# A change to a kernel

A Trainium2 kernel in Tile. Each change is traced through the code before it is run; then its result is given, and at the end why.

## The inputs

From the reference program:

~~~python
D_MODEL = 1024
BATCH = 1
SEQ = 1024
DEPTH = 1
POOL_WINDOWS = (2, 4, 8, 16)
POOL_GROUPS = len(POOL_WINDOWS)
POOL_WIDTH = D_MODEL // 2
POOL_GROUP_DIM = POOL_WIDTH // POOL_GROUPS
HEAD_DIM = 64
N_Q_HEADS = D_MODEL // 128
N_KV_HEADS = 2
Q_PER_KV = N_Q_HEADS // N_KV_HEADS
ATTN_WIDTH = N_Q_HEADS * HEAD_DIM
KV_WIDTH = N_KV_HEADS * HEAD_DIM
WINDOW = 128
BLOCK = WINDOW
ROPE_THETA = 10000.0
N_BRANCHES = 2
IN_COLS = POOL_WIDTH + ATTN_WIDTH + 2 * KV_WIDTH + N_BRANCHES * D_MODEL
SPLITS = (POOL_WIDTH, POOL_WIDTH + ATTN_WIDTH, POOL_WIDTH + ATTN_WIDTH + KV_WIDTH,
          POOL_WIDTH + ATTN_WIDTH + 2 * KV_WIDTH)
N_GROUPS = 4
EXPERTS_PER_GROUP = 8
N_EXPERTS = N_GROUPS * EXPERTS_PER_GROUP
TOP_K = 2
D_EXPERT = D_MODEL // 2
MOE_BLOCK = 128
ALPHA = (2 * DEPTH) ** 0.25
BETA = (8 * DEPTH) ** -0.25
LN_EPS = 1e-5
kernel_name = "hybrid_pool_bandattn_hiermoe_encoder"
_drawn_inputs = setup_inputs
def setup_inputs(seed: int = 0) -> dict:
    key = jax.random.key(seed)
    ks = jax.random.split(key, 24)
    n = jax.random.normal
    f32 = jnp.float32
    C = POOL_GROUP_DIM
    return {
        "x": n(ks[0], (BATCH, SEQ, D_MODEL), f32),
        "w_in": n(ks[1], (DEPTH, D_MODEL, IN_COLS), f32) * D_MODEL ** -0.5,
        "b_in": 0.02 * n(ks[2], (DEPTH, IN_COLS), f32),
        "w_pool_mix": n(ks[3], (DEPTH, POOL_GROUPS, C, C), f32) * C ** -0.5,
        "b_pool_mix": 0.02 * n(ks[4], (DEPTH, POOL_GROUPS, C), f32),
        "pool_scale": 1.0 + 0.1 * n(ks[5], (DEPTH, POOL_WIDTH), f32),
        "attn_sink": 0.5 * n(ks[6], (DEPTH, N_Q_HEADS), f32),
        "w_pool_br": n(ks[7], (DEPTH, POOL_WIDTH, D_MODEL), f32) * POOL_WIDTH ** -0.5,
        "w_attn_br": n(ks[8], (DEPTH, ATTN_WIDTH, D_MODEL), f32) * ATTN_WIDTH ** -0.5,
        "w_o": n(ks[9], (DEPTH, D_MODEL, D_MODEL), f32) * D_MODEL ** -0.5 * BETA,
        "ln1_g": 1.0 + 0.02 * n(ks[10], (DEPTH, D_MODEL), f32),
        "ln1_b": 0.02 * n(ks[11], (DEPTH, D_MODEL), f32),
        "w_router_group": n(ks[12], (DEPTH, D_MODEL, N_GROUPS), f32) * D_MODEL ** -0.5,
        "b_router_group": 0.01 * n(ks[13], (DEPTH, N_GROUPS), f32),
        "w_router_expert": n(ks[14], (DEPTH, D_MODEL, N_EXPERTS), f32) * D_MODEL ** -0.5,
        "b_router_expert": 0.01 * n(ks[15], (DEPTH, N_EXPERTS), f32),
        "w_gate": n(ks[16], (DEPTH, N_EXPERTS, D_MODEL, D_EXPERT), f32) * D_MODEL ** -0.5,
        "w_up": n(ks[17], (DEPTH, N_EXPERTS, D_MODEL, D_EXPERT), f32) * D_MODEL ** -0.5,
        "w_down": n(ks[18], (DEPTH, N_EXPERTS, D_EXPERT, D_MODEL), f32) * D_EXPERT ** -0.5 * BETA,
        "ln2_g": 1.0 + 0.02 * n(ks[19], (DEPTH, D_MODEL), f32),
        "ln2_b": 0.02 * n(ks[20], (DEPTH, D_MODEL), f32),
    }
def setup_inputs(seed=0):
    import zlib
    import numpy as np
    out = dict(_drawn_inputs(seed))
    spreads = {}
    factors = {'b_in': 5.678,
     'b_pool_mix': 5.576,
     'attn_sink': 29.696,
     'b_router_group': 28.661,
     'b_router_expert': 23.646,
     'ln2_g': 8.05,
     'ln2_b': 8.368}
    for name, (base, spread) in spreads.items():
        noise = np.random.default_rng([zlib.crc32(name.encode()), seed]).standard_normal(out[name].shape)
        drawn = base * np.exp(spread * noise) if base else spread * noise
        out[name] = __import__('jax').numpy.asarray(drawn.astype(out[name].dtype))
    for name, factor in factors.items():
        out[name] = (out[name] * factor).astype(out[name].dtype)
    return out
~~~

## The kernel

This version passes the check below. Parts that the changes do not touch are left out, as marked.

~~~python
import math
from contextlib import ExitStack
import numpy as np
import concourse.bass as bass
import concourse.tile as tile
from concourse import mybir
from concourse.bass import ds
from concourse._compat import with_exitstack
F32 = mybir.dt.float32
F32R = mybir.dt.float32r
BF = mybir.dt.bfloat16
I32 = mybir.dt.int32
# ... lines 13 to 15 left out
PSUM = bass.MemoryType.PSUM
DRAM = bass.MemoryType.DRAM
S = 1024
D = 1024
NT = S // 128
KT = D // 128
HD = 64
# ... lines 23 to 26 left out
NE = 32
DE = 512
ALPHA = 2.0 ** 0.25
EPS = 1e-5
OVF_MAX = 40
FIXED = 4
NV = NE - FIXED
CAP_UNIT = 8
CAPS = [128] * 5 + [112, 104, 104, 96, 96, 88, 80, 80] + [72] * 4 + [64] * 10 + [32]
# ... lines 36 to 47 left out
):
# ... lines 49 to 53 left out
    w_pool_br, w_attn_br, w_o, ln1_g, ln1_b, ln2_g, ln2_b = (
# ... lines 55 to 57 left out
    act, dve, pe, pool, sp = nc.scalar, nc.vector, nc.tensor, nc.gpsimd, nc.sync
    const = ctx.enter_context(tc.tile_pool(name="const", bufs=1))
    big = ctx.enter_context(tc.tile_pool(name="big", bufs=NBIG))
    dram = ctx.enter_context(tc.tile_pool(name="dram", bufs=1, space=DRAM))
    ctx.enter_context(tc.manual_schedule())
    def bigtile(shape, dt, name):
        return big.tile(shape, dt, name=name, tag="b")
    def bcast(ap, n, parts=128):
        return bass.AP(tensor=ap.tensor, offset=ap.offset, ap=[[0, parts], [1, n]])
    x1d = dram.tile([S + 128, D], F32, name="x1d")
    accd = dram.tile([S + 128, D], F32, name="accd")
    tabd = dram.tile([RANKS * NE, 2], I32, name="tabd")
    ident = const.tile([128, 128], F32, name="ident")
# ... lines 71 to 79 left out
        pe.matmul(ps, lh, rh, start=first, stop=False)
        pe.matmul(ps, lh, rl, start=False, stop=False)
        pe.matmul(ps, ll, rh, start=False, stop=last)
    HALF = [slice(0, 512), slice(512, 1024)]
# ... lines 84 to 88 left out
    attc = pa.enter_context(tc.tile_pool(name="attc", bufs=1, reuse_waits="tile"))
    attp = pa.enter_context(tc.tile_pool(name="attw", bufs=1, reuse_waits="tile"))
    pap = pa.enter_context(tc.tile_pool(name="pap", bufs=1, space=PSUM, reuse_waits="tile"))
# ... lines 92 to 117 left out
    XP = {}
    def x_turn(i, kk):
        tag, bufs = (("s", 2), (f"pT{i % 2}", 1))[kk]
        XP[i, kk] = pap.tile([128, 4, 128], F32, name="xT", tag=tag, bufs=bufs)
# ... lines 122 to 124 left out
    def x_split(i, kk):
        sl = slice(i * 128, (i + 1) * 128)
# ... lines 127 to 132 left out
        for kk in range(2):
# ... lines 134 to 146 left out
        ps = pap.tile([128, 256], F32, name="kvp", tag="mt"[i % 2])
# ... lines 148 to 167 left out
        ps = pap.tile([128, 2, NKV, 128], F32, name="kTp", tag="o")
# ... lines 169 to 173 left out
    def wkv_split(q, eng=dve):
        sl = slice(2 * q, 2 * q + 2)
# ... lines 176 to 178 left out
    for kk in range(2):
# ... lines 180 to 213 left out
        ps = pap.tile([128, 4, 128], F32, name="qTp", tag="t")
# ... lines 215 to 218 left out
    SC, PR, ST, PT, OP, RS = {}, {}, {}, {}, {}, {}
    def krange(b):
        return max(b - 1, 0), min(b + 1, NT - 1)
    def score(n):
# ... lines 223 to 226 left out
        ps = pap.tile([128, 384], F32, name="sc", tag="s", bufs=2)
# ... lines 228 to 235 left out
            ST[b] = attp.tile([128, 4, NH], F32, name="st", bufs=3)
        st = ST[b]
# ... lines 238 to 241 left out
    def exps(n):
# ... lines 243 to 245 left out
        ps, st = SC[n], ST[b]
        p = attp.tile([128, 384], F32, name="p", bufs=2)
        act.activation(p[:, :nk * 128], ps[:, :nk * 128], AF.Exp, bias=st[:, 1, h:h + 1],
                       scale=HD ** -0.5, accum_out=st[:, 2, h:h + 1])
# ... lines 250 to 254 left out
        for kt in range(k1 - k0 + 1):
# ... lines 256 to 275 left out
    def pv(b, kv, kt):
# ... lines 277 to 281 left out
        st = vS[:, k0 + kt, kv].rearrange("p a d -> p (a d)")
# ... lines 283 to 290 left out
    def norm_a(b):
        st = ST[b]
        dve.tensor_add(st[:, 3, :], sinkb, st[:, 1, :])
        act.activation(st[:, 3, :], st[:, 3, :], AF.Exp)
    def norm_b(b):
        st = ST[b]
# ... lines 297 to 318 left out
    def wq_split(h, part):
        if part == 0:
            wqh[h], wql[h] = [bigtile([128, 4, 512], F32R, f"wq{a}{h}") for a in "hl"]
        sl = slice(2 * part, 2 * part + 2)
# ... lines 323 to 333 left out
    def hl_part(key, q):
# ... lines 335 to 337 left out
        sl = slice(2 * q, 2 * q + 2)
# ... lines 339 to 341 left out
    def gate_fill(n, k):
        if k == 0:
            if n == 0:
                graw[0] = bigtile([128, FILLS, 512], F32, "graw")
            GF[0] = pap.tile([128, 512], F32, name="gf", tag="m")
        c, half = divmod(n, 2)
        hl = WH["g", c]
        mm3(GF[0], (hl[:, 0, k, :], hl[:, 1, k, :]), xpair(k, HALF[half]), k == 0, k == KT - 1)
        if k == KT - 1:
            act.activation(graw[0][:, n, :], GF[0], AF.Identity, bias=bch[:, 12 + c:13 + c])
    def mask_setup():
        dve.tensor_copy(identb, ident)
        dve.tensor_copy(maskb, maskf)
        dve.tensor_scalar(nsinkb, sinkb, -1.0, None, op0=ALU.mult)
# ... lines 356 to 367 left out
    ORDER = {
        "T": [1.05, 1.15, 2.08, 2.48, 5.03, 5.05, 6.05, 7.15],
        "S": [-2.17, -0.94, -0.07, 1.12, 2.01, 2.37, 3.99, 5.04],
# ... lines 371 to 380 left out
        "gate": [-20.41, -17.84, -16.04, -15.58, -15.52],
# ... lines 382 to 384 left out
    def at(b, name, q, fn, *args):
        STEPS.append((NH * b + ORDER[name][q], len(STEPS), fn, args))
    def first(name, q, fn, *args):
        STEPS.append((NH * (FIRST[name][q] - 8.7), len(STEPS), fn, args))
    for i in range(NT):
        if i > 1:
            first("x", i, transpose_x, i)
        first("kv", i, kv_proj, i)
        first("kv_split", i, kv_split, i)
        first("k_turn", i, k_transpose, i)
    for q in range(4):
        first("wq", q, wq_split, q // 2, q % 2)
    for b in range(2):
        for k in range(KT):
            first(f"q{b}", k, q_proj, b, k)
    first("q0_split", 0, q_split, 0)
    for q in range(2):
        first("q0_turn", q, q_transpose, 0, q)
    first("misc", 0, mask_setup)
    first("misc", 1, o_tiles)
    for b in range(NT + FILLS):
        for k in range(KT):
            if b >= NT:
                at(b, "q", k, gate_fill, b - NT, k)
            elif b > 1:
# ... lines 410 to 412 left out
        if b >= NT:
            name = ("gate", "gate2")[b - NT]
# ... lines 415 to 422 left out
        for h in range(NH):
            n = b * NH + h
            at(b, "T", h, p_transpose, n)
            at(b, "S", h, score, n)
# ... lines 427 to 441 left out
    gp = pb.enter_context(tc.tile_pool(name="gp", bufs=1, reuse_waits="tile"))
    gpp = pb.enter_context(tc.tile_pool(name="gpp", bufs=2, space=PSUM, reuse_waits="tile"))
# ... lines 444 to 447 left out
    sp.dma_start(cnt, bass.AP(tensor=c_cnt.tensor, offset=c_cnt.offset, ap=[[0, 128], [1, 64]]))
# ... lines 449 to 464 left out
    def channels(key, half):
        ps = gpp.tile([128, 512], F32, name="gps", bufs=3)
        hl = WH[key]
        for k in range(KT):
            mm3(ps, (hl[:, 0, k, :], hl[:, 1, k, :]), xpair(k, HALF[half]), k == 0, k == KT - 1)
        return ps
    def branch(key, act_hi, act_lo, half):
        ps = gpp.tile([128, 512], F32, name="yps", bufs=3)
        hl = WH[key]
        for g in range(4):
            mm3(ps, (hl[:, 0, g, :], hl[:, 1, g, :]),
                (act_hi[g // 2][:, g % 2, HALF[half]], act_lo[g // 2][:, g % 2, HALF[half]]),
# ... lines 477 to 484 left out
    def pool_setup():
# ... lines 486 to 489 left out
        P["h"] = [bigtile([128, 2, S], F32R, f"ph{j}") for j in range(2)]
        P["l"] = [bigtile([128, 2, S], F32R, f"pl{j}") for j in range(2)]
    W2 = S + 16
    def pool_window(j):
# ... lines 494 to 497 left out
        for s in range(j + 1):
            dst = gp.tile([128, W2], F32, name="wsum", bufs=2)
            a, b_ = (1, 0) if s == 0 else (d // 2, d // 2)
            lo, hi = lo + a, hi - b_
            dve.tensor_add(dst[:, lo:hi], src[:, lo - a:hi - a], src[:, lo + b_:hi + b_])
            src = dst
            d *= 2
        pooled = gp.tile([128, S], F32, name="pooled")
        dve.scalar_tensor_tensor(pooled, src[:, 8:8 + S], 1.0 / w, u[:, 8:8 + S],
                                 op0=ALU.mult, op1=ALU.subtract)
        e = gp.tile([128, 16], F32, name="edge")
        for sl, c0, n in ((0, 0, w // 2), (8, S - w // 2 + 1, w // 2 - 1)):
            if n <= 0:
                continue
            dve.tensor_mul(e[:, sl:sl + n], src[:, 8 + c0:8 + c0 + n], cnt[:, j, sl:sl + n])
            dve.tensor_sub(pooled[:, c0:c0 + n], e[:, sl:sl + n], u[:, 8 + c0:8 + c0 + n])
        hl = bigtile([128, 2, S], F32R, "poolhl")
        split(hl[:, 0], hl[:, 1], pooled)
        P["pooled", j] = hl
    def pool_mix(j):
        hl, mix = P["pooled", j], WH["mix"]
        m = gp.tile([128, S], F32, name="pooled")
        for half in range(2):
            ps = gpp.tile([128, 512], F32, name="yps", bufs=3)
            mm3(ps, (mix[:, 0, j, :], mix[:, 1, j, :]), (hl[:, 0, HALF[half]], hl[:, 1, HALF[half]]),
                True, True)
            dve.tensor_scalar(m[:, HALF[half]], ps, pmb[:, 0, j:j + 1], pmb[:, 1, j:j + 1],
                              op0=ALU.add, op1=ALU.mult)
        split(P["h"][j // 2][:, j % 2], P["l"][j // 2][:, j % 2], m)
    SG = {}
    def project(s):
        kind, j = steps[s]
        last = s + 1 == len(steps)
        if kind == "u":
            dst = gp.tile([128, W2], F32, name="u")
            P["u", j] = dst
            pool.memset(dst[:, 0:8], 0.0)
            pool.memset(dst[:, 8 + S:], 0.0)
            dst, fn, bcol = dst[:, 8:8 + S], AF.Identity, j
        else:
            dst = gp.tile([128, S], F32, name="sig", bufs=2)
            fn, bcol = AF.Sigmoid, 4 + (8 if kind == "a" else 0) + j
            SG[s] = dst
        for half in range(2):
            if 2 * s + half < FILLS:
                act.activation(dst[:, HALF[half]], graw[0][:, 2 * s + half, :], fn)
            else:
                ps = channels(("g", s), half)
                act.activation(dst[:, HALF[half]], ps, fn, bias=bch[:, bcol:bcol + 1])
            if half == 0 and s:
# ... lines 548 to 554 left out
    def combine(s):
# ... lines 556 to 560 left out
        if s == 0:
            for q in range(4):
                mg[q] = bigtile([128, KT, 256], F32, f"mg{q}")
        for half in range(2):
            yps = branch(("b", s), oh if kind == "a" else P["h"], ol if kind == "a" else P["l"], half)
            if kind == "p":
                dve.tensor_mul(sig[:, HALF[half]], yps, sig[:, HALF[half]])
            for q in range(2):
                m = mg[2 * half + q][:, j, :]
                sq = sig[:, half * 512 + q * 256:half * 512 + (q + 1) * 256]
# ... lines 571 to 575 left out
    def load_wo(j):
        wo.append(bigtile([128, 2, D], F32, f"wo{j}"))
        sp.dma_start(wo[j], w_o[j * 256:(j + 1) * 256].rearrange("(k p) c -> p k c", p=128))
    def split_wo(j, eng=None):
        if j == len(woh):
            woh.append(bigtile([128, 2, D], F32R, f"woh{j}"))
            wol.append(bigtile([128, 2, D], F32R, f"wol{j}"))
            act.activation(woh[j], wo[j], AF.Copy)
        if eng != act:
            (eng or dve).tensor_sub(wol[j], wo[j], f(woh[j]))
    tri = const.tile([128, 2, 128], BF, name="tri")
    pay = const.tile([128, NT, 2, 2], I32, name="pay")
    ovc = const.tile([128, 8, NE], F32, name="ovc")
    ordc = const.tile([128, 3 * NV], F32, name="ordc")
    crow = const.tile([128, 1], F32, name="crow")
    ahot = const.tile([128, NT, NE], BF, name="ahot")
    def routing_setup():
        trif = bigtile([128, 2, 128], F32, "trif")
# ... lines 594 to 596 left out
        sp.dma_start(ovc.rearrange("p j e -> p (j e)"), bcast(c_ovf, 8 * NE))
        sp.dma_start(ordc, bcast(c_ord, 3 * NV))
        sp.dma_start(crow, c_row)
        tab0 = bigtile([128, RANKS * NE // 128, 2], I32, "tab0")
        sp.dma_start(tab0, c_tab)
        sp.dma_start(tabd.rearrange("(p n) c -> p n c", p=128), tab0)
        zt = bigtile([128, D], F32, "zt")
        pool.memset(zt, 0.0)
        sp.dma_start(x1d[S:S + 128], zt)
        sp.dma_start(accd[S:S + 128], zt)
# ... lines 607 to 630 left out
    def m_split(i, k0=0, k1=KT):
        if i not in MS:
            MS[i] = bigtile([128, 2, KT, 128], F32R, "mhl")
        hl = MS[i]
        src = mg[i // 2][:, k0:k1, (i % 2) * 128:(i % 2) * 128 + 128]
        act.activation(hl[:, 0, k0:k1], src, AF.Copy)
# ... lines 637 to 644 left out
    rp_ = pc.enter_context(tc.tile_pool(name="rp", bufs=1, reuse_waits="tile"))
    rpp = pc.enter_context(tc.tile_pool(name="rpp", bufs=2, space=PSUM, reuse_waits="tile"))
    ln_gb = rp_.tile([128, 2, D], F32, name="ln_gb")
    ln_g, ln_b = ln_gb[:, 0], ln_gb[:, 1]
    wr = rp_.tile([128, KT, 36], F32, name="wr")
# ... lines 650 to 652 left out
    sp.dma_start(br[:, 0:4], bcast(b_rg, 4))
    sp.dma_start(br[:, 4:36], bcast(b_re, 32))
    rc = rp_.tile([128, 48], F32, name="rc")
    sp.dma_start(rc, bass.AP(tensor=c_route.tensor, offset=c_route.offset, ap=[[0, 128], [1, 48]]))
    rev4, rev8 = rc[:, 0:4], rc[:, 4:12]
    gbT = rp_.tile([128, 2, KT], F32, name="gbT")
    sp.dma_start(gbT[:, 0], ln1_g.rearrange("(k p) -> p k", p=128))
    sp.dma_start(gbT[:, 1], ln1_b.rearrange("(k p) -> p k", p=128))
    sp.dma_start(ln_g, bcast(ln1_g, D))
    sp.dma_start(ln_b, bcast(ln1_b, D))
    eio = rp_.tile([1, NE], BF, name="eio")
    lgc = rp_.tile([128, 2, 36], F32, name="lgc")
    wg = rp_.tile([128, KT, 36], F32, name="wg")
    def logit_setup():
# ... lines 667 to 670 left out
        for c in (1, 0):
            dve.tensor_mul(wg, wr, gbT[:, c, :, None].to_broadcast([128, KT, 36]))
            dve.tensor_reduce(s2[:, c], wg.rearrange("p k c -> p c k"), axis=AX.X, op=ALU.add)
        ps = rpp.tile([128, 2, 36], F32, name="lgcp", tag="lp", bufs=1)
        pe.matmul(ps, ones, s2, start=True, stop=True)
        dve.tensor_copy(lgc[:, 0], ps[:, 0])
        dve.tensor_add(lgc[:, 1], ps[:, 1], br)
    def rstd_of(r, v, t):
        dve.tensor_scalar(v, v, EPS, 0.5, op0=ALU.add, op1=ALU.mult)
        ti = t.bitcast(I32)
        dve.tensor_scalar(ti, v.bitcast(I32), 1, None, op0=ALU.logical_shift_right)
        dve.tensor_scalar(r.bitcast(I32), ti, -1.0, float(0x5F3759DF - 0x400000 - 2 ** 31), op0=ALU.mult,
                          op1=ALU.add)
        for _ in range(3):
            dve.scalar_tensor_tensor(t, r, v, r, op0=ALU.mult, op1=ALU.mult)
            dve.scalar_tensor_tensor(r, t, 1.5, r, op0=ALU.subtract, op1=ALU.mult)
    XR, Z, X1 = {}, {}, {}
    def load_xr(i):
        XR[i] = rp_.tile([128, D], F32, name="xr", bufs=2)
        sp.dma_start(XR[i], x[i * 128:(i + 1) * 128])
    def out_proj(i, k0, k1):
# ... lines 692 to 694 left out
        for a, b in [(k0, k1)] if i == 0 else [(k, k + 1) for k in range(k0, k1)]:
            for half, k in [(half, k) for half in range(2) for k in range(a, b)]:
                mm3(Z[i][half], (hl[:, 0, k, :], hl[:, 1, k, :]),
                    (woh[k // 2][:, k % 2, HALF[half]], wol[k // 2][:, k % 2, HALF[half]]),
                    k == 0, k == KT - 1)
    def residual(i):
        r = rp_.tile([128, D], F32, name="r", bufs=3)
        st = rp_.tile([128, 2, 6], F32, name="bnst", bufs=2)
        for half in range(2):
            dve.scalar_tensor_tensor(r[:, HALF[half]], XR[i][:, HALF[half]], ALPHA, Z[i][half],
                                     op0=ALU.mult, op1=ALU.add)
        for half in range(2):
            dve.bn_stats(st[:, half, :], r[:, HALF[half]])
        mv = rp_.tile([128, 8], F32, name="mv", bufs=2)
        dve.bn_aggr(mv[:, 0:2], st)
        rstd_of(mv[:, 2:3], mv[:, 1:2], mv[:, 3:4])
        dve.scalar_tensor_tensor(mv[:, 4:5], mv[:, 0:1], -1.0, mv[:, 2:3], op0=ALU.mult, op1=ALU.mult)
        lt = rp_.tile([128, 36], F32, name="lt", bufs=2)
        dve.scalar_tensor_tensor(lt, lgc[:, 0], mv[:, 4:5], lgc[:, 1], op0=ALU.mult, op1=ALU.add)
        X1[i], MV1[i], LT[i] = r, mv, lt
    def norm1(i):
        x1, mv = X1[i], MV1[i]
        act.activation(x1, x1, AF.Identity, scale=mv[:, 2:3], bias=mv[:, 4:5])
        scale1(i, pool, slice(0, D))
    def scale1(i, eng, sl):
        x1 = X1[i]
        eng.tensor_mul(x1[:, sl], x1[:, sl], ln_g[:, sl])
        eng.tensor_add(x1[:, sl], x1[:, sl], ln_b[:, sl])
# ... lines 723 to 725 left out
    def scale_acc(i):
        ACC[i] = rp_.tile([128, D], F32, name="acc", bufs=1)
        act.activation(ACC[i], X1[i], AF.Copy, scale=ALPHA)
    def store_acc(i):
        sp.dma_start(accd[i * 128:(i + 1) * 128], ACC[i])
    MV1, LT, XT1, LP = {}, {}, {}, {}
    def r_transposed(i):
        XT1[i] = rp_.tile([128, KT, 128], F32, name="x1T")
        for kk in range(2):
            ps = rpp.tile([128, 4, 128], F32, name="x1Tp", bufs=2)
            for c in range(4):
                k = 4 * kk + c
                pe.transpose(ps[:, c, :], X1[i][:, k * 128:(k + 1) * 128], ident)
            act.activation(XT1[i][:, 4 * kk:4 * kk + 4, :], ps, AF.Copy)
    def logits(i):
        LP[i] = rpp.tile([128, 36], F32, name="lp", bufs=1)
        for k in range(KT):
            pe.matmul(LP[i], XT1[i][:, k, :], wg[:, k, :], start=(k == 0), stop=(k == KT - 1))
    RT = {}
    def route_a(i):
        lg = rp_.tile([128, 36], F32, name="lg")
        dve.scalar_tensor_tensor(lg, LP[i], MV1[i][:, 2:3], LT[i], op0=ALU.mult, op1=ALU.add)
# ... lines 748 to 754 left out
        def first(x, m, rev, scr, k, h):
            dve.scalar_tensor_tensor(scr, x, m, rev, op0=ALU.is_ge, op1=ALU.mult)
            dve.tensor_reduce(k, scr, axis=AX.X, op=ALU.max)
            dve.tensor_scalar(h, scr, k, None, op0=ALU.is_equal)
        dve.tensor_reduce(v[0], G, axis=AX.X, op=ALU.max)
        dve.tensor_scalar(v[7], v[0], -1.0, None, op0=ALU.mult)
        act.activation(ex, G, AF.Exp, bias=v[7], accum_out=v[2])
        first(G, v[0], rev4, c4, v[1], hg)
        em = rp_.tile([128, NG, EPG], F32, name="em")
        dve.tensor_mul(em, lg[:, 4:36].rearrange("p (g e) -> p g e", g=NG),
                       hg[:, :, None].to_broadcast([128, NG, EPG]))
        dve.tensor_reduce(sel, em.rearrange("p g e -> p e g"), axis=AX.X, op=ALU.add)
        dve.tensor_reduce(v[3], sel, axis=AX.X, op=ALU.max)
        first(sel, v[3], rev8, c8, v[4], hot[:, 0])
        dve.scalar_tensor_tensor(sel, hot[:, 0], -3.0e38, sel, op0=ALU.mult, op1=ALU.add)
        dve.tensor_reduce(v[5], sel, axis=AX.X, op=ALU.max)
        act.activation(v[8], v[3], AF.Exp, scale=-1.0, bias=v[5])
        first(sel, v[5], rev8, c8, v[6], hot[:, 1])
        a = rp_.tile([128, 2, NG, EPG], F32, name="ah", bufs=2)
        ash = [128, 2, NG, EPG]
        dve.tensor_mul(a, hg[:, None, :, None].to_broadcast(ash), hot[:, :, None, :].to_broadcast(ash))
        dve.scalar_tensor_tensor(v[9], v[8], 1.0, v[2], op0=ALU.add, op1=ALU.mult)
        av = a.rearrange("p c g e -> p c (g e)")
        dve.tensor_add(ahot[:, i, :], av[:, 0], av[:, 1])
        dve.reciprocal(v[9], v[9])
# ... lines 780 to 789 left out
    def route_b(i):
        rk, av = RT[i]
        idf = rp_.tile([128, 2], F32, name="idf")
        for c in range(2):
            dve.scalar_tensor_tensor(av[:, c], rk, 1.0, av[:, c], op0=ALU.mult, op1=ALU.mult,
                                     accum_out=idf[:, c:c + 1])
        idx = rp_.tile([128, 2], I32, name="idx", bufs=4)
        dve.tensor_copy(idx, idf)
        for c in range(2):
            pool.memset(spacer, 0.0)
            st = pool.indirect_dma_start(
                out=tabd, out_offset=bass.IndirectOffsetOnAxis(ap=idx[:, c:c + 1], axis=0),
                in_=pay[:, i, c, :], in_offset=None)
            for prev in SCAT:
                tc.declare_no_dep(st.ins, prev.ins, reason="each row has one writer")
            SCAT.append(st)
# ... lines 806 to 809 left out
    for q, r in enumerate(list(range(1, 7)) + [0] + list(range(7, WIDE))):
        if few and q % 3 != 2:
            order.append(few.pop(0))
        order.append(r)
    RANK = {FIXED + q: r for q, r in enumerate(order + few + [NV - 1])}
    TWICE = next(p for p in RANK if RANK[p] == 0)
    ROWS = {p: CAPS[RANK[p]] if p in RANK else 128 for p in range(NE)}
    ROWS["v"], ROWS["o"] = SECOND, 128
    EXP = {p: p for p in range(FIXED)}
    BLOCKS = []
    for p in range(NE):
        BLOCKS.append((p, p))
        if p == TWICE:
            BLOCKS.append(("v", p))
    SEQ, prev = [], None
    for b, p in BLOCKS:
        SEQ += [(b, p, c) for c in range(4)] + ([prev + (4,), prev + (5,)] if prev else [])
        prev = b, p
    SEQ += [prev + (4,), prev + (5,)]
    LOADS = []
    for b, p, c in SEQ:
        if (p, c) not in LOADS:
            LOADS.append((p, c))
    GA = 3
    ASIDE = {5: [("sg", 1, 1), ("h", 1, 1), ("xin", GA, 2)], 7: [("hT", 2, 2)] * 2, 11: [("y", 2, 2)] * 2}
# ... lines 835 to 837 left out
    W = {}
    CUTS = {k: 2 for k in LOADS[-4:]}
    def load_chunk(key, e, eng=sp, aside=None):
# ... lines 841 to 845 left out
        n = src.shape[1]
        W[key], k = [], 0
        if not aside:
            t, m = bigtile(list(src.shape), F32, "we"), n // CUTS.get(key, 1)
            W[key] = [(t[:, q:q + m], slice(q, q + m)) for q in range(0, n, m)]
        for tag, bufs, m in aside or []:
            W[key].append((mp.tile([128, m] + list(src.shape[2:]), F32, name=tag, bufs=bufs), slice(k, k + m)))
            k += m
        for t, sl in W[key]:
            eng.dma_start(t, src[:, sl, :])
    WS = {}
    def w_split(key, low=True, high=True):
        if high:
            WS[key] = [bigtile([128, 2, D] if key[1] > 3 else [128, 4, DE], F32R, "we" + a) for a in "hl"]
        hi, lo = WS[key]
        for raw, sl in W[key]:
            if high:
                act.activation(hi[:, sl], raw, AF.Copy)
            if low:
                dve.tensor_sub(lo[:, sl], raw, f(hi[:, sl]))
    loaded = [0]
    def load_to(n, eng=sp):
        while loaded[0] < min(n, len(LOADS)):
            key = LOADS[QUEUE[loaded[0]]]
            expert(key[0])
            load_chunk(key, EXP[key[0]], eng, ASIDE.get(QUEUE[loaded[0]]))
            loaded[0] += 1
    def expert(p):
        if p not in EXP:
            EXP[p] = nc.values_load(perm[0:1, RANK[p]:RANK[p] + 1], engines=[mybir.EngineType.SP], min_val=FIXED,
# ... lines 876 to 879 left out
    for i in range(NT):
# ... lines 881 to 899 left out
        out_proj(i, kb, KT)
# ... lines 901 to 919 left out
    tabv = tabd.rearrange("(r e) c -> r e c", e=NE)
# ... lines 921 to 923 left out
    for q in range(1, AHEAD):
        w_split(LOADS[q], low=False)
    slots = const.tile([128, FIXED, 2], I32, name="slots")
    sp.dma_start(slots, tabv[0:128, 0:FIXED, :])
# ... lines 928 to 932 left out
    cnf = const.tile([128, NE], F32, name="cnf")
    dve.tensor_copy(cnf, cn)
    perm = const.tile([128, NV], I32, name="perm")
    rk28 = const.tile([128, NV], F32, name="rk28")
    novi = const.tile([128, 1], I32, name="novi")
# ... lines 938 to 941 left out
    dve.tensor_tensor(osq, key[:, None, :].to_broadcast(sq), key[:, :, None].to_broadcast(sq), op=ALU.is_gt)
    dve.tensor_reduce(rk28, osq, axis=AX.X, op=ALU.add)
    dve.tensor_tensor(osq, rk28[:, None, :].to_broadcast(sq), ordc[:, 2 * NV:, None].to_broadcast(sq),
                      op=ALU.is_equal)
    dve.tensor_mul(osq, osq, ordc[:, None, NV:2 * NV].to_broadcast(sq))
    dve.tensor_reduce(key, osq, axis=AX.X, op=ALU.add)
# ... lines 948 to 951 left out
    mp = pd.enter_context(tc.tile_pool(name="mp", bufs=2, reuse_waits="tile"))
    mpp = pd.enter_context(tc.tile_pool(name="mpp", bufs=1, space=PSUM, reuse_waits="tile"))
    OV = {}
    def overflow_setup():
        rk = rk28
        cap = mp.tile([128, NE], F32, name="cap", bufs=1)
        pool.memset(cap[:, :FIXED], float(NE * ROWS[0]))
        pool.memset(cap[:, FIXED:], float(CAPS[-1] // CAP_UNIT))
        steps = [q for q, d in [(q, CAPS[q - 1] - CAPS[q]) for q in range(1, NV)] + [(1, ROWS["v"])]
                 for _ in range(d // CAP_UNIT)]
        for n, q in enumerate(steps):
            dve.scalar_tensor_tensor(cap[:, FIXED:], rk, float(q), cap[:, FIXED:], op0=ALU.is_lt, op1=ALU.add)
            if n % 3 == 2:
                yield
        dve.tensor_scalar(cap[:, FIXED:], cap[:, FIXED:], float(NE * CAP_UNIT), None, op0=ALU.mult)
        ct = mp.tile([128, NE], F32, name="ct", bufs=1)
        dve.tensor_add(ct, cnf, ovc[:, 0, :])
        sh = [128, 8, NE]
        yield
        dve.tensor_add(ovc, ovc, cap[:, None, :].to_broadcast(sh))
        yield
        val = mp.tile(sh, F32, name="val", bufs=1)
        dve.tensor_tensor(val, ovc, ct[:, None, :].to_broadcast(sh), op=ALU.is_lt)
        yield
        pos = mp.tile([128, 8 * NE], F32, name="pos", bufs=1)
        vflat = val.rearrange("p j e -> p (j e)")
        dve.tensor_tensor_scan(pos, vflat, vflat, 0.0, op0=ALU.add, op1=ALU.bypass)
        yield
        dve.tensor_copy(novi, pos[:, 8 * NE - 1:])
        dve.tensor_mul(pos, pos, vflat)
        ctr = mp.tile([128, 1], F32, name="ctr", bufs=1)
        pool.memset(ctr, 1.0)
        OV.update(pos=pos, val=vflat, ctr=ctr)
    def overflow_next():
        v = mp.tile([128, 1], F32, name="ov", bufs=1)
        e = mp.tile([128, 1], I32, name="oe", bufs=1)
        ix = mp.tile([128, 1], I32, name="oix", bufs=1)
        dve.scalar_tensor_tensor(OV["val"], OV["pos"], OV["ctr"], ovc.rearrange("p j e -> p (j e)"),
                                 op0=ALU.is_equal, op1=ALU.mult, accum_out=v)
        dve.tensor_scalar(OV["ctr"], OV["ctr"], 1.0, None, op0=ALU.add)
        dve.tensor_copy(e, v)
        dve.tensor_scalar(e, e, NE - 1, None, op0=ALU.bitwise_and)
        dve.tensor_scalar(v, v, crow, None, op0=ALU.add)
        dve.tensor_copy(ix, v)
        return e, ix
    XIN, XT, H, HT, IDX = {}, {}, {}, {}, {}
# ... lines 998 to 1017 stand in the diff
            return
        expert(p)
        r0, n = (128 if b == "v" else 0), ROWS[b]
        IDX[b] = mp.tile([128, 2], I32, name="psl", bufs=8)
        sp.dma_start(IDX[b][:n], tabv[r0:r0 + n, ds(EXP[p], 1), :].rearrange("r o c -> r (o c)"))
    def gather(b):
        n = ROWS[b]
        XIN[b] = mp.tile([128, D], F32, name="xin", bufs=GA)
        pool.indirect_dma_start(out=XIN[b][:n], out_offset=None, in_=x1d,
                                in_offset=bass.IndirectOffsetOnAxis(ap=IDX[b][:n, 0:1], axis=0))
    def x_transpose(b):
        n = ROWS[b]
        XT[b] = mp.tile([128, 2, KT, 128], F32R, name="xinT", bufs=1)
        for kk in range(2):
            ps = mpp.tile([128, 4, 128], F32, name="xtp", bufs=2)
            for c in range(4):
                k = 4 * kk + c
# ... lines 1035 to 1041 stand in the diff
    GU, YP, LOW, SGT = {}, {}, {}, {}
    def chunk(b, p, c):
        wh, wl = WS[p, c]
        n = ROWS[b]
        if c < 4:
            t = c // 2
            if c % 2 == 0:
                GU[b, t] = mpp.tile([128, DE], F32, name=("gate", "up")[t])
# ... lines 1050 to 1056 stand in the diff
        else:
            if c == 4:
                YP[b] = [mpp.tile([128, 512], F32, name="yp", bufs=2) for _ in range(2)]
            for k in range(2):
# ... lines 1061 to 1073 stand in the diff
        SGT[b] = mp.tile([128, DE], F32, name="sg", bufs=1)
        act.activation(SGT[b][:n], GU[b, 0][:n], AF.Silu)
    def hidden(b):
        n = ROWS[b]
        if few_rows(b):
            add_low(GU[b, 1], LOW[b, 1])
        else:
            gated(b)
        sg = SGT[b]
        H[b] = mp.tile([128, DE], F32, name="h", bufs=1)
        dve.tensor_mul(H[b][:n], GU[b, 1][:n], sg[:n])
    def h_transpose(b):
        n = ROWS[b]
        ps = mpp.tile([128, 4, 128], F32, name="htp")
        for c in range(4):
# ... lines 1089 to 1095 stand in the diff
    def low_y(b):
        LOW[b, "y"] = mp.tile([64, D], F32R, name="lowy", tag="y", bufs=2)
        for half in range(2):
            take_low(LOW[b, "y"][:, HALF[half]], YP[b][half])
# ... lines 1100 to 1116 stand in the diff
        place(*BLOCKS[q])
        gather(BLOCKS[q][0])
    load_to(L4, pool)
    x_transpose(0)
    w_split(LOADS[2], high=False)
    load_to(NBIG + len(ASIDE) - AHEAD, pool)
    NB = len(BLOCKS)
    ORD = {b: q for q, (b, p) in enumerate(BLOCKS)}
    for q in range(2, FIXED):
        place(*BLOCKS[q])
    last = {}
    for t, (b, p, c) in enumerate(SEQ):
        last[LOADS.index((p, c))] = t
    def unsplit(n):
        return sum(k >= n for k in ASIDE)
    SPLIT, room, q = [], [], 0
    for t, (b, p, c) in enumerate(SEQ):
        q = max(q, LOADS.index((p, c)))
        SPLIT.append(min(q + AHEAD + 1, len(LOADS) - (t < len(SEQ) - 2)))
        n = SPLIT[t - 1] if t else AHEAD
        room.append(NBIG - 2 * sum(last[k] >= t for k in range(SPLIT[t])) + n + unsplit(n))
    split_ = [AHEAD]
    def run_ahead(t):
        while split_[0] < SPLIT[t]:
            w_split(LOADS[split_[0]])
            split_[0] += 1
        n = SPLIT[t - 1] if t else AHEAD
        load_to(min([room[t] + SPLIT[t] + unsplit(SPLIT[t]) - n - unsplit(n)] + room[t + 1:] +
                    [max(SPLIT[t] + NEAR, FULL)]))
    waiting, pieces = [], overflow_setup()
    for t, (b, p, c) in enumerate(SEQ):
        if c not in LATE:
            run_ahead(t)
        chunk(b, p, c)
        if waiting and c == 1:
            add_y(waiting[0])
            finish(waiting.pop())
        o = ORD[b]
        nxt = [u[0] for u in BLOCKS[o + 1:o + 1 + GA]] + [None] * GA
        if few_rows(b):
            if c in (1, 3):
                low_part(b, c // 2)
            if c == 3:
                add_low(GU[b, 0], LOW[b, 0])
                gated(b)
        if c == 3:
            if not few_rows(b):
                hidden(b)
            if nxt[0] is not None:
                x_transpose(nxt[0])
            if few_rows(b):
                hidden(b)
        if c == 4 and nxt[0] is not None:
            h_transpose(nxt[0])
        if t == 5:
            h_transpose(0)
        if t == 2:
            for q in range(2, GA):
# ... lines 1175 to 1200 stand in the diff
        ev = nc.values_load(e[0:1, 0:1], engines=[mybir.EngineType.SP], min_val=0, max_val=NE - 1)
        for c in range(6):
            load_chunk(("o", c), ev)
        IDX["o"] = mp.tile([128, 2], I32, name="psl", bufs=8)
        pool.indirect_dma_start(out=IDX["o"], out_offset=None, in_=tabd,
                                in_offset=bass.IndirectOffsetOnAxis(ap=ix, axis=0))
        gather("o")
        x_transpose("o")
        for c in range(4):
            w_split(("o", c))
            chunk("o", "o", c)
        hidden("o")
        h_transpose("o")
        for c in (4, 5):
# ... lines 1215 to 1279 stand in the diff
_OUTS = [((1, 1024, 1024), 'float32')]
def _constants():
    p = np.arange(128)
    f32 = np.float32
    c = {}
    c["c_ident"] = np.eye(128, dtype=f32)
    inv = (f32(10000.0) ** (-np.arange(0, HD, 2, dtype=f32) / f32(HD))).astype(f32)
    ang = np.arange(S, dtype=f32)[:, None] * inv[None, :]
    cos, sin = np.cos(ang).astype(f32), np.sin(ang).astype(f32)
    c["c_rope"] = np.stack([np.concatenate([cos, cos], 1), np.concatenate([-sin, sin], 1)], 1)
    mask = np.zeros((128, 2, 128), f32)
    mask[:, 0] = np.where(p[None, :] < p[:, None], f32(-1e30), f32(0))
    mask[:, 1] = np.where(p[None, :] > p[:, None], f32(-1e30), f32(0))
    c["c_mask"] = mask
    cnt = np.ones((4, 16), f32)
    for g in range(4):
        w = 2 << g
        for t in range(w // 2):
            cnt[g, t] = f32(1) / f32(t + w // 2)
        for n in range(w // 2 - 1):
            t = S - w // 2 + 1 + n
            cnt[g, 8 + n] = f32(1) / f32(S - (t - w // 2))
    c["c_cnt"] = cnt.reshape(-1)
    route = np.zeros(48, f32)
    route[0:4] = 4 - np.arange(4)
    route[4:12] = 8 - np.arange(8)
    route[12:44] = np.arange(32) / 32
    c["c_route"] = route
    tri = np.zeros((128, 2, 128), f32)
    tri[:, 0] = np.where(p[:, None] < p[None, :], 32.0, 0.0)
# ... lines 1310 to 1312 left out
    tab[:, :, 0] = S + (np.arange(RANKS) % 128)[:, None]
# ... lines 1314 to 1321 left out
    c["c_row"] = (S * NE + NE * p.astype(f32))[:, None].copy()
    return c
def kernel(**inputs):
# ... lines 1325 to 1332 left out
    for name, a in given.items():
        arrays[f"in_{name}_dram"] = a
        args.append(nc.dram_tensor(f"in_{name}_dram", a.shape, _mybir.dt.from_np(a.dtype), kind="ExternalInput").ap())
    for i, (shape, dtype) in enumerate(_OUTS):
        dt = _mybir.dt.from_np(np.dtype(dtype))
        args.append(nc.dram_tensor(f"out_{i}_dram", shape, dt, kind="ExternalOutput").ap())
# ... lines 1339 to 1343 left out
~~~

## The check

Each version is built for the chip and then run in the instruction-level simulator with its race detector on. The run must end, and the outputs must be finite and agree with the reference within bounds. A version can fail by a data race, a semaphore race, a deadlock, NaN or inf, wrong values, a read of memory that it has not written, or a refusal by the build. The simulator fills memory that was never written with NaN and refuses most reads of bytes that still belong to an earlier tile. Tile gives a tile its slot at its first write; tiles of one tag take their slots in the order in which the code first writes them, while other ready work may be reordered; a deadlock over slots is found when the kernel is built.

## Change 1, to the kernel above

~~~diff
--- before.py
+++ after.py
@@ -998,20 +998,23 @@
     identr = const.tile([64, 64], F32R, name="identr")
     act.activation(identr, ident[:64, :64], AF.Copy)
     def few_rows(b):
-        return ROWS[b] == 64
-    def side_by_side(t, kt):
-        return t.rearrange("p a k n -> p (a k n)")[:, :kt * 128].rearrange("p (k a n) -> p k a n", a=2, n=64)
+        return ROWS[b] <= 64
+    def side_by_side(t, kt, n):
+        return t.rearrange("p a k n -> p (a k n)")[:, :kt * 2 * n].rearrange("p (k a n) -> p k a n", a=2, n=n)
     def pairs(ps, t, k, w, first, last):
         wh, wl = w
+        n = t.shape[-1]
         if not last:
-            pe.matmul(ps, t[:, k], wh, start=first, stop=False)
-        pe.matmul(ps[:64], t[:, k, 0], wl, start=False, stop=False)
+            pe.matmul(ps[:2 * n], t[:, k], wh, start=first, stop=False)
+        pe.matmul(ps[:n], t[:, k, 0], wl, start=False, stop=False)
         if last:
-            pe.matmul(ps, t[:, k], wh, start=False, stop=True)
+            pe.matmul(ps[:2 * n], t[:, k], wh, start=False, stop=True)
     def take_low(dst, ps):
-        act.activation(dst, ps[64:], AF.Copy)
+        n = dst.shape[0]
+        act.activation(dst, ps[n:2 * n], AF.Copy)
     def add_low(ps, low):
-        pe.matmul(ps[:64], identr, low, start=False, stop=True, skip_group_check=True)
+        n = low.shape[0]
+        pe.matmul(ps[:n], identr[:n, :n], low, start=False, stop=True, skip_group_check=True)
     def place(b, p):
         if p < FIXED:
             IDX[b] = slots[:, p, :]
@@ -1035,7 +1038,7 @@
                 pe.transpose(ps[:, c, :n], XIN[b][:n, k * 128:(k + 1) * 128], ident[:n, :n])
             sl = slice(4 * kk, 4 * kk + 4)
             if few_rows(b):
-                t = side_by_side(XT[b], KT)
+                t = side_by_side(XT[b], KT, n)
                 split(t[:, sl, 0], t[:, sl, 1], ps[:, :, :n])
             else:
                 split(XT[b][:, 0, sl, :n], XT[b][:, 1, sl, :n], ps[:, :, :n])
@@ -1050,7 +1053,7 @@
             for k in range(4):
                 kk = 4 * (c % 2) + k
                 if few_rows(b):
-                    pairs(GU[b, t], side_by_side(XT[b], KT), kk, (wh[:, k, :], wl[:, k, :]), kk == 0, kk == KT - 1)
+                    pairs(GU[b, t], side_by_side(XT[b], KT, n), kk, (wh[:, k, :], wl[:, k, :]), kk == 0, kk == KT - 1)
                     continue
                 mm3(GU[b, t][:n], (XT[b][:, 0, kk, :n], XT[b][:, 1, kk, :n]), (wh[:, k, :], wl[:, k, :]),
                     kk == 0, kk == KT - 1)
@@ -1061,13 +1064,13 @@
                 kk = 2 * (c - 4) + k
                 for half in range(2):
                     if few_rows(b):
-                        pairs(YP[b][half], side_by_side(HT[b], 4), kk, (wh[:, k, HALF[half]], wl[:, k, HALF[half]]),
+                        pairs(YP[b][half], side_by_side(HT[b], 4, n), kk, (wh[:, k, HALF[half]], wl[:, k, HALF[half]]),
                               kk == 0, kk == 3)
                         continue
                     mm3(YP[b][half][:n], (HT[b][:, 0, kk, :n], HT[b][:, 1, kk, :n]),
                         (wh[:, k, HALF[half]], wl[:, k, HALF[half]]), kk == 0, kk == 3)
     def low_part(b, t):
-        LOW[b, t] = mp.tile([64, DE], F32R, name="low", tag=("sg", "h")[t], bufs=1)
+        LOW[b, t] = mp.tile([ROWS[b], DE], F32R, name="low", tag=("sg", "h")[t], bufs=1)
         take_low(LOW[b, t], GU[b, t])
     def gated(b):
         n = ROWS[b]
@@ -1089,7 +1092,7 @@
             pe.transpose(ps[:, c, :n], H[b][:n, c * 128:(c + 1) * 128], ident[:n, :n])
         HT[b] = mp.tile([128, 2, 4, 128], F32R, name="hT")
         if few_rows(b):
-            t = side_by_side(HT[b], 4)
+            t = side_by_side(HT[b], 4, n)
             split(t[:, :, 0], t[:, :, 1], ps[:, :, :n])
         else:
             split(HT[b][:, 0, :, :n], HT[b][:, 1, :, :n], ps[:, :, :n])
@@ -1100,17 +1103,109 @@
     def add_y(b):
         for half in range(2):
             add_low(YP[b][half], LOW[b, "y"][:, HALF[half]])
+    Y = {}
+    def weighted(b, n):
+        Y[b] = mp.tile([128, D], F32, name="y", bufs=2)
+        for half in range(2):
+            act.activation(Y[b][:n, HALF[half]], YP[b][half][:n], AF.Copy, scale=IDX[b][:n, 1:2].bitcast(F32))
     def finish(b):
         n = ROWS[b]
-        y = mp.tile([128, D], F32, name="y", bufs=2)
-        g = IDX[b][:n, 1:2].bitcast(F32)
+        weighted(b, n)
+        pool.indirect_dma_start(out=accd, out_offset=bass.IndirectOffsetOnAxis(ap=IDX[b][:n, 0:1], axis=0),
+                                in_=Y[b][:n], in_offset=None, compute_op=ALU.add)
+    A, B = BLOCKS[-2][0], BLOCKS[-1][0]
+    NA, NB_ = ROWS[A], ROWS[B]
+    assert NA <= 96 and NB_ == 32
+    R, MV = {}, {}
+    fx = const.tile([128, 2], F32, name="fx")
+    fxi = const.tile([128, 1], I32, name="fxi")
+    fxf = const.tile([128, 2], F32, name="fxf")
+    epst = const.tile([128, 1], F32, name="epst")
+    epst2 = const.tile([128, 1], F32, name="epst2")
+    pool.memset(fx, 0.0)
+    pool.memset(epst, EPS)
+    GROUPS = ((0, 1), (2, 3), (4, 5), (6, 7, "f"))
+    for q, grp in enumerate(GROUPS):
+        t = const.tile([128, len(grp), 6], F32, name=f"mv{q}")
+        for k, i in enumerate(grp):
+            MV[i] = t, k
+    LG = []
+    def place_again():
+        v = fx.bitcast(I32)
+        sp.dma_start(v[:NA], tabv[0:NA, ds(EXP[A], 1), :].rearrange("r o c -> r (o c)"))
+        sp.dma_start(v[96:], tabv[0:NB_, ds(EXP[B], 1), :].rearrange("r o c -> r (o c)"))
+        sp.dma_start(IDX[B][NB_:2 * NB_], tabv[0:NB_, ds(EXP[B], 1), :].rearrange("r o c -> r (o c)"))
+    SAME = {}
+    def same_tokens():
+        m = mp.tile([128, D], F32, name="same", tag="xin", bufs=GA)
+        dve.tensor_scalar(fxi, fx.bitcast(I32)[:, 0:1], S - 1, None, op0=ALU.bitwise_and)
+        dve.tensor_copy(fxf[:, 0:1], fxi)
+        dve.tensor_copy(fxf[:2 * NB_, 1:2], IDX[B][:2 * NB_, 0:1])
+        dve.tensor_copy(m[:, 0:128], fxf[:, 0:1].to_broadcast([128, 128]))
+        ps = mpp.tile([128, 128], F32, name="fxp", tag="htp")
+        pe.transpose(ps, m[:, 0:128], ident)
+        for q, n in ((0, NA), (1, 2 * NB_)):
+            SAME[q] = m[:n, 128 * (q + 1):128 * (q + 2)]
+            dve.tensor_scalar(SAME[q], ps[:n], fxf[:n, q:q + 1], None, op0=ALU.is_equal)
+    def load_rows():
+        t = bigtile([128, 2, D], F32, "ln_gb2")
+        LG.extend([t[:, 0], t[:, 1]])
+        sp.dma_start(LG[0], bcast(ln2_g, D))
+        sp.dma_start(LG[1], bcast(ln2_b, D))
+        for i in range(0, NT, 2):
+            t = bigtile([128, 2, D], F32, "r2")
+            for q in range(2):
+                R[i + q] = t[:, q]
+                sp.dma_start(R[i + q], accd[(i + q) * 128:(i + q + 1) * 128])
+        R["f"] = mp.tile([128, D], F32, name="rf", tag="xin", bufs=GA)
+        pool.indirect_dma_start(out=R["f"], out_offset=None, in_=accd,
+                                in_offset=bass.IndirectOffsetOnAxis(ap=fxi, axis=0))
+    def col(i, c):
+        t, k = MV[i]
+        return t[:, k, c:c + 1]
+    JUNK = []
+    def stats_act(i):
+        if not JUNK:
+            JUNK.append(mp.tile([128, D], F32, name="junk", tag="xin", bufs=GA))
+        junk = JUNK[0]
+        act.activation(junk, R[i], AF.Copy, scale=-1.0 / (32 * D), accum_out=col(i, 4))
+        act.activation(col(i, 0), col(i, 4), AF.Copy, scale=-32.0)
+        act.activation(junk, R[i], AF.Square, scale=1.0 / 32, bias=col(i, 4), accum_out=col(i, 1))
+    def stats_dve(i):
+        t, k = MV[i]
+        st = mp.tile([128, 2, 6], F32, name="bnst2", bufs=1)
+        for c in range(2):
+            dve.bn_stats(st[:, c, :], R[i][:, HALF[c]])
+        dve.bn_aggr(t[:, k, 0:2], st)
+    def root(mv):
+        act.activation(mv[:, :, 3], mv[:, :, 1], AF.Sqrt, bias=epst)
+        act.activation(mv[:, :, 5], mv[:, :, 1], AF.Copy, scale=-0.5, bias=-0.5 * EPS)
+    def rstd2(mv):
+        r, t, u = mv[:, :, 2], mv[:, :, 3], mv[:, :, 5]
+        dve.reciprocal(r, t)
+        dve.tensor_mul(t, r, r)
+        dve.tensor_mul(t, t, u)
+        dve.scalar_tensor_tensor(r, t, 1.5, r, op0=ALU.add, op1=ALU.mult)
+    def scale(i):
+        dve.scalar_tensor_tensor(R[i], R[i], col(i, 0), LG[0], op0=ALU.subtract, op1=ALU.mult)
+    def shift(i, sl=slice(0, D)):
+        dve.scalar_tensor_tensor(R[i][:, sl], R[i][:, sl], col(i, 2), LG[1][:, sl], op0=ALU.mult, op1=ALU.add)
+    def finish2(i):
+        for sl in HALF if i == NT - 1 else [slice(0, D)]:
+            shift(i, sl)
+            sp.dma_start(out[i * 128:(i + 1) * 128, sl], R[i][:, sl])
+    def put_rows(rows, dst=out):
+        pool.indirect_dma_start(out=dst, out_offset=bass.IndirectOffsetOnAxis(ap=rows, axis=0), in_=R["f"],
+                                in_offset=None)
+    def mv_of(q):
+        return MV[GROUPS[q][0]][0]
+    FP = {}
+    def fix_rows(q):
+        b, n = ((A, NA), (B, 2 * NB_))[q]
         for half in range(2):
-            if half and b == BLOCKS[-1][0]:
-                dve.tensor_scalar(y[:n, HALF[half]], YP[b][half][:n], g, None, op0=ALU.mult)
-            else:
-                act.activation(y[:n, HALF[half]], YP[b][half][:n], AF.Copy, scale=g)
-        pool.indirect_dma_start(out=accd, out_offset=bass.IndirectOffsetOnAxis(ap=IDX[b][:n, 0:1], axis=0),
-                                in_=y[:n], in_offset=None, compute_op=ALU.add)
+            if q == 0:
+                FP[half] = mpp.tile([128, DE], F32, name=("gate", "up")[half])
+            pe.matmul(FP[half], SAME[q], Y[b][:n, HALF[half]], start=(q == 0), stop=(q == 1))
     PLACE, FULL, NEAR = 6, 90, 5
     LATE = (3, 4)
     for q in range(2):
@@ -1175,26 +1270,57 @@
                 gather(BLOCKS[q][0])
         if c in LATE:
             run_ahead(t)
+        if t == len(SEQ) - 7:
+            same_tokens()
         if c == 3:
             for u in range(o + PLACE if o else FIXED, min(o + PLACE + 1, NB)):
                 place(*BLOCKS[u])
+                if u == NB - 1:
+                    place_again()
             if nxt[GA - 1] is not None:
                 gather(nxt[GA - 1])
             if o >= NB - 18:
                 next(pieces, None)
         if c == 5:
-            if few_rows(b):
+            if b == A:
+                weighted(A, NA)
+                act.activation(epst2, epst, AF.Sqrt)
+                stats_act(1)
+            elif b == B:
+                weighted(B, 2 * NB_)
+            elif few_rows(b):
                 low_y(b)
                 waiting.append(b)
             else:
                 finish(b)
-    assert next(pieces, 0) == 0
-    ln_gb2 = bigtile([128, 2, D], F32, "ln_gb2")
-    ln_g2, ln_b2 = ln_gb2[:, 0], ln_gb2[:, 1]
-    sp.dma_start(ln_g2, bcast(ln2_g, D))
-    sp.dma_start(ln_b2, bcast(ln2_b, D))
-    epst = const.tile([128, 1], F32, name="epst")
-    pool.memset(epst, EPS)
+            if o == NB - 3:
+                load_rows()
+    assert next(pieces, 0) == 0 and not waiting
+    for q in range(2):
+        fix_rows(q)
+    stats_dve(0)
+    root(mv_of(0))
+    scale(0)
+    scale(1)
+    rstd2(mv_of(0))
+    finish2(0)
+    finish2(1)
+    for half in range(2):
+        dve.tensor_add(R["f"][:, HALF[half]], R["f"][:, HALF[half]], FP[half])
+    put_rows(fxi, accd)
+    for q in range(1, len(GROUPS)):
+        for i in (2, 3, "f", 4, 5, 6, 7)[(0, 2, 5)[q - 1]:(2, 5, 7)[q - 1]]:
+            stats_act(i)
+        root(mv_of(q))
+    for q in range(1, len(GROUPS)):
+        for i in GROUPS[q]:
+            scale(i)
+        rstd2(mv_of(q))
+        for i in GROUPS[q]:
+            if i != "f":
+                finish2(i)
+    shift("f")
+    put_rows(fxi)
     nov = nc.values_load(novi[0:1, 0:1], min_val=0, max_val=OVF_MAX)
     with tc.For_i(0, nov, 1):
         e, ix = overflow_next()
@@ -1215,65 +1341,17 @@
             w_split(("o", c))
             chunk("o", "o", c)
         finish("o")
+        dve.tensor_scalar(fxi, IDX["o"][:, 0:1], S - 1, None, op0=ALU.bitwise_and)
+        R["f"] = mp.tile([128, D], F32, name="rf", tag="xin", bufs=GA)
+        pool.indirect_dma_start(out=R["f"], out_offset=None, in_=accd,
+                                in_offset=bass.IndirectOffsetOnAxis(ap=fxi, axis=0))
+        stats_dve("f")
+        root(mv_of(-1))
+        scale("f")
+        rstd2(mv_of(-1))
+        shift("f")
+        put_rows(fxi)
     pd.close()
-    lp2 = ctx.enter_context(tc.tile_pool(name="lp2", bufs=2, reuse_waits="tile"))
-    R = {}
-    for i in range(0, NT, 2):
-        t = bigtile([128, 2, D], F32, "r2")
-        for q in range(2):
-            R[i + q] = t[:, q]
-            sp.dma_start(R[i + q], accd[(i + q) * 128:(i + q + 1) * 128])
-    MV = {}
-    for i0 in range(0, NT, 2):
-        MV[i0] = lp2.tile([128, 2, 6], F32, name="mv2", bufs=NT // 2)
-    def col(i, c):
-        return MV[i - i % 2][:, i % 2, c:c + 1]
-    def stats_act(i):
-        junk = lp2.tile([128, D], F32, name="junk", bufs=1)
-        act.activation(junk, R[i], AF.Copy, scale=-1.0 / (32 * D), accum_out=col(i, 4))
-        act.activation(col(i, 0), col(i, 4), AF.Copy, scale=-32.0)
-        act.activation(junk, R[i], AF.Square, scale=1.0 / 32, bias=col(i, 4), accum_out=col(i, 1))
-    def stats_dve(i):
-        st = lp2.tile([128, 2, 6], F32, name="bnst2")
-        for c in range(2):
-            dve.bn_stats(st[:, c, :], R[i][:, HALF[c]])
-        dve.bn_aggr(MV[i - i % 2][:, i % 2, 0:2], st)
-    def root(i0):
-        mv = MV[i0]
-        act.activation(mv[:, :, 3], mv[:, :, 1], AF.Sqrt, bias=epst)
-        act.activation(mv[:, :, 5], mv[:, :, 1], AF.Copy, scale=-0.5, bias=-0.5 * EPS)
-    def rstd2(i0):
-        mv = MV[i0]
-        r, t, u = mv[:, :, 2], mv[:, :, 3], mv[:, :, 5]
-        dve.reciprocal(r, t)
-        dve.tensor_mul(t, r, r)
-        dve.tensor_mul(t, t, u)
-        dve.scalar_tensor_tensor(r, t, 1.5, r, op0=ALU.add, op1=ALU.mult)
-    def scale(i):
-        dve.scalar_tensor_tensor(R[i], R[i], col(i, 0), ln_g2, op0=ALU.subtract, op1=ALU.mult)
-    def finish2(i):
-        for sl in HALF if i == NT - 1 else [slice(0, D)]:
-            dve.scalar_tensor_tensor(R[i][:, sl], R[i][:, sl], col(i, 2), ln_b2[:, sl], op0=ALU.mult, op1=ALU.add)
-            sp.dma_start(out[i * 128:(i + 1) * 128, sl], R[i][:, sl])
-    act.activation(lp2.tile([128, 1], F32, name="rt"), epst, AF.Sqrt)
-    stats_dve(0)
-    stats_act(1)
-    root(0)
-    stats_dve(2)
-    stats_act(3)
-    root(2)
-    scale(0)
-    for i in range(4, NT):
-        stats_act(i)
-        if i % 2:
-            root(i - 1)
-    for i0 in range(0, NT, 2):
-        if i0:
-            scale(i0)
-        scale(i0 + 1)
-        rstd2(i0)
-        finish2(i0)
-        finish2(i0 + 1)
 _INS = ['x', 'w_in', 'b_in', 'w_pool_mix', 'b_pool_mix', 'pool_scale', 'attn_sink', 'w_pool_br',
         'w_attn_br', 'w_o', 'ln1_g', 'ln1_b', 'w_router_group', 'b_router_group', 'w_router_expert',
         'b_router_expert', 'w_gate', 'w_up', 'w_down', 'ln2_g', 'ln2_b']
~~~

### Trace

1. The diff, hunk by hunk.
 - `few_rows` becomes `<= 64`. `side_by_side`, `pairs`, `take_low` and `add_low` take n from shapes, so PSUM rows are [:2n] and [n:2n].
 - `x_transpose`, `chunk`, `h_transpose` and `low_part` pass n. `low_part` uses tags sg/h with a [ROWS[b], DE] tile.
 - `finish` is split into `weighted` (tag y, 2 bufs) plus a scatter-add to `accd`.
 - New const tiles: fx, fxi, fxf, epst, epst2, mv0..mv3. New helpers: `place_again`, `same_tokens` (tags xin and htp), `load_rows` (five tiles of tag "b", one of tag xin, a gather indexed by fxi), and `fix_rows` (PSUM tags gate/up); the stats helpers are moved up from the tail (junk now on tag xin).
 - The main loop calls `same_tokens` at t = len(SEQ)-7, `place_again` in place work, and `load_rows` at c == 5 of block NB-3. A and B no longer scatter.
 - The tail normalises rows in the still open pool, writes corrected rows to `accd` and `out`, and the overflow loop renormalises its own rows. The pool `lp2` is removed.

2. Block B at n = 32. `CAPS` ends in 32, `RANK` gives its last entry NV-1 = 27, so ROWS[B] = 32 and B is now few. `pairs` writes ps[:64] and ps[:32]. The first matmul has `start=True` over partitions 0-63 and both quadrants are covered before ps[:32] accumulates. `take_low` reads ps[32:64], a quadrant start, into a [32, 512] tile. `add_low` uses identr[:32, :32] into ps[:32]. Shapes agree, and for 64 rows everything reduces to the old numbers.

3. Does the view fit for n = 32? `side_by_side(XT, 8, 32)` takes 8*64 = 512 of 2048 elements and makes [128, 8, 2, 32]. `t.shape[-1]` is 32, and t[:, k] is a 64-column stationary operand. It fits.

4. B's down projection. `weighted(B, 64)` scales YP rows 0-63 by IDX[B][:64, 1]. Rows 32-63 come from `place_again`, which writes `IDX[B][NB_:2 * NB_]` after place(B), as the call follows `place(*BLOCKS[u])` with u == NB-1. High and low rows thus carry the same token and weight, and SAME[1] sums them. The algebra holds.

5. Padding in fx. With NA ≤ 96, rows NA..95 stay 0 from the memset, so they name token 0. Padding tokens S + r mask to r. Each such row gathers a real row and receives every matching contribution, so repeated destinations receive equal data. The skill's DMA page says a repeated row in a plain scatter keeps one writer's data, so equal writers do no harm. Padding slots gather x1d[S:], which is zeroed through `zt`, so they add zero.

6. Does `load_rows` see block NB-3's scatter? If NB-3 were a 64-row block, its `finish` would wait for the next c == 1. The definitions of `few` and `WIDE` are left out. The code treats A as not few (`weighted(A, NA)` with no low part), and `assert ... not waiting` covers only the end. The printed lines do not settle it.

7. Positions in SEQ. Each block appends its own c = 0..3, then the previous block's c = 4, 5; the final line appends B's 4, 5. With X = BLOCKS[NB-3], the tail is:
 - X,5 at len-9
 - B,0 at len-8; B,1 at len-7; B,2 at len-6; B,3 at len-5
 - A,4 at len-4; A,5 at len-3
 - B,4 at len-2; B,5 at len-1
 
 Check: after X,5 come 4 + 2 + 2 = 8 items, so X,5 is indeed at len-9.

8. Who writes fxi before its first read? `fxi = const.tile([128, 1], I32, name="fxi")` has no memset; only fx and epst get one. Its first writer is `dve.tensor_scalar(fxi, fx.bitcast(I32)[:, 0:1], S - 1, ...)` inside `same_tokens`, called at `t == len(SEQ) - 7`. The first reader is in `load_rows`: `in_offset=bass.IndirectOffsetOnAxis(ap=fxi, axis=0)`, called when c == 5 and o == NB - 3, which is t = len-9.
 The read is traced two iterations before the write. ORD enumerates BLOCKS, so A is NB-2 and B is NB-1, and NB-3 is X; no off-by-one rescues it.

9. Could the scheduler move the write ahead? Dependencies follow the order in the code. The later write to fxi is a write after read against the gather, so Tile orders it after. No other printed line writes fxi: the overflow loop's `dve.tensor_scalar(fxi, IDX["o"]...)` is later still. The gather therefore takes 128 offsets from bytes that were never written, on every schedule.

10. Slots of tag xin. Order: XIN[A], XIN[B], rf, same, junk, with GA = 3. rf takes the slot of X's input, transposed at c == 3 of the block before X. same follows XIN[A], whose last read is x_transpose(A) during X's c == 3. junk follows XIN[B], read at A's c == 3. None of these waits on itself.

11. Tag "b": five tiles are held to the end while later splits still need slots. NBIG and AHEAD are left out, so the sum cannot be formed. Live weights shrink near the end, since no expert follows B.

12. Remaining items. FP[0] and FP[1] reuse gate and up after B's last use. `fix_rows` opens with start at q = 0 and stops at q = 1 over all 128 rows. "fxp" is [128, 128] F32, within one bank of htp. `put_rows(fxi)` writes `out` after the direct stores; its ordering needs tracking on `out`, whose binding is not printed.

13. Weighing. The certain fault is the gather of R["f"] reading fxi before `same_tokens` fills it. It does not depend on timing, and comes before the tail questions of step 12. Steps 6 and 11 remain open but are not shown to fail. The expected failure is a read of never-written memory, with garbage row indices as the immediate consequence; a refusal when the build meets the unwritten tile is the second possibility.

Verdict before the run: it reads memory that it has not written, or goes out of bounds (chance of passing: 6 in 100).

### Result

The version read memory that it had not written, or went out of bounds.

~~~text
RuntimeError: Attempt to read data for sbuf tensor fxi_5571 (id: 557) accessed memory that's uninitialized
~~~

## Trying a fix

Step 8 of the trace found this fault: `fxi_5571` is the const tile `fxi`, read by the gather in `load_rows` at len(SEQ)-9 and first written in `same_tokens` at len(SEQ)-7. The write must precede that gather; `fx` is filled by then.

~~~diff
--- before.py
+++ after.py
@@ -1139,5 +1139,4 @@
     def same_tokens():
         m = mp.tile([128, D], F32, name="same", tag="xin", bufs=GA)
-        dve.tensor_scalar(fxi, fx.bitcast(I32)[:, 0:1], S - 1, None, op0=ALU.bitwise_and)
         dve.tensor_copy(fxf[:, 0:1], fxi)
         dve.tensor_copy(fxf[:2 * NB_, 1:2], IDX[B][:2 * NB_, 0:1])
@@ -1149,4 +1148,5 @@
             dve.tensor_scalar(SAME[q], ps[:n], fxf[:n, q:q + 1], None, op0=ALU.is_equal)
     def load_rows():
+        dve.tensor_scalar(fxi, fx.bitcast(I32)[:, 0:1], S - 1, None, op0=ALU.bitwise_and)
         t = bigtile([128, 2, D], F32, "ln_gb2")
         LG.extend([t[:, 0], t[:, 1]])
~~~

All 128 offsets are written before the gather, from `fx`, which `memset` and `place_again` filled at block NB-7. No tile or slot order changes, so the build should hold. The remaining risks were hidden by the first fault: repeated rows in `put_rows`, the order of writes to `out`, and whether block NB-3, likely 72 rows, has scattered before `load_rows`. A pass is more likely than not. Chance of passing: 76 in 100.

The patched version passed the check.

The run confirms that writing `fxi` before the gather cures the fault; the patched version was not run on a chip. The moved line adds no wait beyond the one that the gather needs and gives up no part of the change. The overflow loop already fills `fxi` before its own gather, so no other place needs mending. The "likely 72 rows" of the forecast guesses at left-out lines. Its words on `fx` are loose: `pool.memset(fx, 0.0)` comes before the loop, and only `place_again` is called in block NB-7.

## Why change 1 failed

The deciding rule is the check's: memory has to be written before it is read. Tile orders dependent accesses to the same bytes as the code issues them, so it cannot bring a later write forward to serve an earlier gather.

Before the change there was no `fxi`. The last stage loaded `accd` in plain row ranges, and each indexed gather followed the write of its own index tile.

A chip would be harmed: the gather would use leftover SBUF bytes as row numbers, and `put_rows` would later store those wrong rows in `accd` and `out` (not run).

The trace in hindsight. Step 8, on the positions counted in step 7, decided it, and step 9 rightly ruled out a rescue by the scheduler. Steps 6, 11 and 12 left doubts resting on unprinted lines: the size class of block NB-3, the slots of tag "b", and the binding of `out`. The patched version keeps the call positions, the tiles and `put_rows` as they were and passes the check, so none of these doubts fails it there. Step 1 has slips that do not bear on the result: `side_by_side` is handed n as an argument, `low_part` uses `ROWS[b]`, and `epst` was a const tile before the change too.

To carry over. When a change hooks helpers into an unrolled loop at hand-counted positions, write out the order of the calls and check that the bytes of each tile are written before they are first read, the index tile of a gather included.
